# A change to a kernel

A Trainium2 kernel in Tile. Each change is traced through the code before it is run; then its result is given, and at the end why.

## The inputs

From the reference program:

~~~python
D_MODEL = 2048
BATCH = 1
SEQ = 512
DEPTH = 1
ATTN_WIDTH = D_MODEL // 2
HEAD_DIM_ATTN = 128
N_HEADS_ATTN = ATTN_WIDTH // HEAD_DIM_ATTN
DILATION_PATTERNS = ((128, 1), (512, 4), (2048, 16))
RET_WIDTH = D_MODEL // 2
N_HEADS_RET = 4
RET_V_DIM = RET_WIDTH // N_HEADS_RET
RET_QK_DIM = RET_V_DIM // 2
RET_CHUNK = 128
MIX_WIDTH = ATTN_WIDTH + RET_WIDTH
IN_SPLIT_SIZES = (ATTN_WIDTH, ATTN_WIDTH, ATTN_WIDTH, ATTN_WIDTH,
                  N_HEADS_RET * RET_QK_DIM, N_HEADS_RET * RET_QK_DIM, RET_WIDTH, RET_WIDTH)
IN_PROJ_WIDTH = sum(IN_SPLIT_SIZES)
IN_SPLIT_IDX = tuple(int(i) for i in np.cumsum(IN_SPLIT_SIZES)[:-1])
NORM_EPS = 1e-6
MASK_VALUE = -1e30
kernel_name = "hybrid_dilated_attn_retention_encoder"
_drawn_inputs = setup_inputs
def setup_inputs(seed: int = 0) -> dict:
    key = jax.random.key(seed)
    ks = jax.random.split(key, 10)
    f32 = jnp.float32
    x = jax.random.normal(ks[0], (BATCH, SEQ, D_MODEL), f32)
    c = jax.random.normal(ks[1], (BATCH, D_MODEL), f32)
    norm_gain = 1.0 + 0.02 * jax.random.normal(ks[2], (DEPTH, D_MODEL), f32)
    w_ada = 0.5 * D_MODEL ** -0.5 * jax.random.normal(ks[3], (DEPTH, D_MODEL, 3 * D_MODEL), f32)
    b_ada = 0.02 * jax.random.normal(ks[4], (DEPTH, 3 * D_MODEL), f32)
    w_in = D_MODEL ** -0.5 * jax.random.normal(ks[5], (DEPTH, D_MODEL, IN_PROJ_WIDTH), f32)
    w_out = MIX_WIDTH ** -0.5 * jax.random.normal(ks[6], (DEPTH, MIX_WIDTH, D_MODEL), f32)
    gamma = 1.0 - jnp.exp2(-5.0 - jnp.arange(N_HEADS_RET, dtype=f32))
    base_logit = jnp.log(gamma) - jnp.log1p(-gamma)
    ret_decay_logit_f = base_logit[None] + 0.1 * jax.random.normal(ks[7], (DEPTH, N_HEADS_RET), f32)
    ret_decay_logit_b = base_logit[None] + 0.1 * jax.random.normal(ks[8], (DEPTH, N_HEADS_RET), f32)
    final_gain = 1.0 + 0.02 * jax.random.normal(ks[9], (D_MODEL,), f32)
    return {"x": x, "c": c, "norm_gain": norm_gain, "w_ada": w_ada, "b_ada": b_ada,
            "w_in": w_in, "w_out": w_out, "ret_decay_logit_f": ret_decay_logit_f,
            "ret_decay_logit_b": ret_decay_logit_b, "final_gain": final_gain}
def setup_inputs(seed=0):
    import zlib
    import numpy as np
    out = dict(_drawn_inputs(seed))
    spreads = {}
    factors = {'norm_gain': 8.0, 'b_ada': 3.662, 'final_gain': 2.789}
    for name, (base, spread) in spreads.items():
        noise = np.random.default_rng([zlib.crc32(name.encode()), seed]).standard_normal(out[name].shape)
        drawn = base * np.exp(spread * noise) if base else spread * noise
        out[name] = __import__('jax').numpy.asarray(drawn.astype(out[name].dtype))
    for name, factor in factors.items():
        out[name] = (out[name] * factor).astype(out[name].dtype)
    return out
~~~

## The kernel

This version passes the check below. Parts that the changes do not touch are left out, as marked.

~~~python
import math
from contextlib import ExitStack
import concourse.bass as bass
import concourse.tile as tile
from concourse import mybir
from concourse.masks import make_identity
from concourse._compat import with_exitstack
F32 = mybir.dt.float32
F32R = mybir.dt.float32r
I32 = mybir.dt.int32
AF = mybir.ActivationFunctionType
ALU = mybir.AluOpType
AX = mybir.AxisListType
PSUM = bass.MemoryType.PSUM
P = 128
D = 2048
S = 512
NT = S // P
NK = D // P
HD = 128
N_HEADS_A = 8
RET_V = 256
EPS = 1e-6
SLOPES = [2.0 ** (-8.0 * (h + 1.0) / N_HEADS_A) for h in range(N_HEADS_A)]
SCALE = HD ** -0.5
MASK = -1e30
TW = 2 * S - P
OFF = S - P
OFF_QA, OFF_KA, OFF_VA, OFF_ZA = 0, 1024, 2048, 3072
OFF_QR, OFF_KR, OFF_VR, OFF_ZR = 4096, 4608, 5120, 6144
UC = 256
CHUNKS = [1, 2, 2, 3, 4, 4]
N_PERSIST = 2
ADA_SPAN = 0.65
TAB_SPAN = 16
WARM = 9
WARM2 = 1
LATE_AT = 7, 8
LAG = 3
RAW, WB, LOOK, LEAD, EB, YB = 3, 3, 2, 4, 1, 22
GR = 2
GATE_RATE = 0.9
N_FIRST = 13
AR = 3
@with_exitstack
def trunk_kernel(ctx, tc, x, c, norm_gain, w_ada, b_ada, w_in, w_out, dec_f, dec_b, final_gain, out):
    nc = tc.nc
    x2, o2 = x[0], out[0]
    wi, wo, wa = w_in[0], w_out[0], w_ada[0]
    const = ctx.enter_context(tc.tile_pool(name="const", bufs=1))
    wp = ctx.enter_context(tc.tile_pool(name="wp", bufs=2))
    psP = ctx.enter_context(tc.tile_pool(name="psP", bufs=4, space=PSUM))
    psA = ctx.enter_context(tc.tile_pool(name="psA", bufs=3, space=PSUM))
    psM = ctx.enter_context(tc.tile_pool(name="psM", bufs=1, space=PSUM))
    small = ctx.enter_context(tc.tile_pool(name="small", bufs=8))
    def bank(pool, nm):
        return pool.tile([P, 512], F32, tag="b", name=nm)
    turn = [0]
    def bank4(nm):
        turn[0] += 1
        return bank(psA if turn[0] % 4 else psM, nm)
    def f32(ap):
        return ap.bitcast(F32)
    def raw_tile():
        return wp.tile([P, 1024], F32, tag="raw", name="raw", bufs=RAW)
    def rsqrt_mean(dst, ss, inv_n, n):
        ms = small.tile([P, 4], F32, tag="ms", name="ms")
        nc.vector.tensor_scalar(ms[:, :n], ss, inv_n, EPS, op0=ALU.mult, op1=ALU.add)
        nc.gpsimd.tensor_tensor(dst, ms[:, :n], mhalf[:, :n], op=ALU.pow)
    def mm3(o, lh, ll, rh, rl, start, stop, swap=False):
        nc.tensor.matmul(o, lh, rh, start=start, stop=False, skip_group_check=True)
        for a, b in ((ll, rh), (lh, rl)) if swap else ((lh, rl), (ll, rh)):
            nc.tensor.matmul(o, a, b, start=False, stop=stop and b is (rl if swap else rh), skip_group_check=True)
    c_row = const.tile([NK, P], F32, name="c_row")
    hp_scope = ExitStack()
    hp = hp_scope.enter_context(tc.tile_pool(name="hp", bufs=1, side="right"))
    hh = [hp.tile([P, S], F32R, name=f"hh{k}") for k in range(NK)]
    groups = [range(sum(CHUNKS[:i]), sum(CHUNKS[: i + 1])) for i in range(len(CHUNKS))]
    xt_tiles = {i: hp.tile([P, len(g), S], F32, tag=f"g{i}", name=f"xT{i}") for i, g in enumerate(groups) if i}
    xT = {k: xt_tiles[i][:, k - groups[i][0], :] for i in xt_tiles for k in groups[i]}
    hl = [None] * NK
    xn_scope = ExitStack()
    aap = xn_scope.enter_context(tc.tile_pool(name="aap", bufs=2, side="right"))
    x_scope = ExitStack()
    xp = x_scope.enter_context(tc.tile_pool(name="xp", bufs=1, side="right"))
    raw0 = []
    bg_row = const.tile([48, P], F32, name="bg_row")
    for n in range(4):
        raw = aap.tile([P, 1024], F32, tag="araw" if n < AR else "aacc", name="araw", bufs=AR if n < AR else None)
        rv = raw.rearrange("p (a b f) -> p a b f", a=4, b=2)
        for b in range(2):
            nc.sync.dma_start(
                rv[:, :, b],
                wa[n * 4 * P : (n + 1) * 4 * P, b * D : b * D + P].rearrange("(a p) f -> p a f", p=P),
            )
            if n + b == 0:
                nc.sync.dma_start(c_row, c.rearrange("b (k p) -> (b k) p", p=P))
        raw0.append(rv)
        if n == 1:
            nc.sync.dma_start(bg_row[0:32, :], b_ada[:, 0 : 2 * D].rearrange("b (k p) -> (b k) p", p=P))
            nc.sync.dma_start(bg_row[32:48, :], norm_gain.rearrange("b (k p) -> (b k) p", p=P))
    ssx = const.tile([P, NT, 2], F32, name="ssx")
    rsx = const.tile([P, NT], F32, name="rsx")
    xn = []
    for t in range(NT):
        xt = xp.tile([P, D], F32, name=f"xt{t}")
        for h in range(2):
            hs = slice(h * 1024, (h + 1) * 1024)
            nc.sync.dma_start(xt[:, hs], x2[t * P : (t + 1) * P, hs])
        xn.append(xt)
    ident = const.tile([P, P], F32, name="ident")
    make_identity(nc, ident)
    ones = const.tile([P, P], F32, name="ones")
    nc.gpsimd.memset(ones, 1.0)
    mhalf = const.tile([P, 4], F32, name="mhalf")
    nc.gpsimd.memset(mhalf, -0.5)
    mln2 = const.tile([P, 1], F32, name="mln2")
    nc.gpsimd.memset(mln2, -math.log(2.0))
    ps0 = bank(psM, "ps0")
    nc.tensor.transpose(ps0[:, 0:NK], c_row, ident[0:NK, 0:NK])
    ct = const.tile([P, NK], F32, name="ct")
    ce = const.tile([P, NK], F32, name="ce")
# ... lines 123 to 126 left out
    av = const.tile([P, NK], F32, name="av")
    sv = const.tile([P, NK], F32, name="sv")
    md = const.tile([P, 2 * NK], F32, name="md")
    pin = tc.keep_in_program_order
    marks = {}
    def after(ins, ref):
        tc.add_manual_dep(
            ins.ins,
            ref.ins.name,
            mybir.DependencyInfo(mybir.DependencyClass.NoSync, mybir.DependencyReason.DATA),
            reason="after",
        )
    def make_h(k, nk, k_first):
        tmp = aap.tile([P, S], F32, tag="ht", name="ht", bufs=4)
        a, b = av[:, k : k + 1], sv[:, k : k + 1]
        nc.scalar.activation(hh[k], xT[k], AF.Identity, scale=a, bias=b)
        if k_first == 1:
            nc.vector.tensor_scalar(tmp, xT[k], a, b, op0=ALU.mult, op1=ALU.add)
        else:
            nc.scalar.activation(tmp, xT[k], AF.Identity, scale=a, bias=b)
        tmps[k] = tmp
    def make_hl(k, nk, k_first):
        if k == k_first:
            i = [g[0] for g in groups].index(k)
            new = hp.tile([P, nk, S], F32R, tag=f"g{i}", name=f"hl{k}")
            for j in range(nk):
                hl[k + j] = new[:, j, :]
        nc.vector.tensor_tensor(hl[k], tmps[k], f32(hh[k]), op=ALU.subtract)
    tmps = {}
    def h_pieces(k0, nk):
        return [(lambda f=f, k=k: f(k, nk, k0)) for f in (make_h, make_hl) for k in range(k0, k0 + nk)]
    def ada_pieces(k0, nk):
        n = nk * P
        acc = aap.tile([P, 2, 4 * P], F32, tag="aacc", name="aacc")
        npc = max(1, 1024 // (2 * n))
        raws = {}
        def load(kr):
            raw = aap.tile([P, 1024], F32, tag="araw", name="araw", bufs=AR)
            rv = raw[:, : npc * 2 * n].rearrange("p (a b f) -> p a b f", a=npc, b=2)
            src = wa[kr * P : (kr + npc) * P, 0 : 2 * D].rearrange(
                "(a p) (b f) -> p a b f", p=P, b=2
            )[:, :, :, k0 * P : k0 * P + n]
            if npc == 1:
                nc.sync.dma_start(rv[:, 0], src[:, 0])
            else:
                for b in range(2):
                    nc.sync.dma_start(rv[:, :, b], src[:, :, b])
            raws[kr] = rv
# ... lines 175 to 188 left out
        def sums():
# ... lines 190 to 203 left out
            for b in range(2):
# ... lines 205 to 210 left out
                for j in range(nk):
                    junk = aap.tile([P, P], F32, tag="junk", name="junk")
# ... lines 213 to 220 left out
        def step(i):
            if i >= AR:
                add(krs[i - AR])
            if i < len(krs):
                load(krs[i])
        return (
            [(lambda i=i: step(i)) for i in range(len(krs) + AR)]
            + [sums]
            + h_pieces(k0, nk)
        )
    nc.tensor.transpose(ps0[:, 64:112], bg_row, ident[0:48, 0:48])
    bg = const.tile([P, 48], F32, name="bg")
    nc.vector.tensor_copy(bg, ps0[:, 64:112])
    nc.vector.tensor_scalar_add(bg[:, 16:32], bg[:, 16:32], 1.0)
    acc0 = [aap.tile([P, 2 * P], F32, tag="acc0", name="acc0") for _ in range(2)]
    for k in range(NK):
        rv, c1 = raw0[k // 4][:, k % 4], ct[:, k : k + 1]
        if k < 2:
            nc.vector.tensor_scalar_mul(acc0[k], rv, c1)
        else:
            nc.vector.scalar_tensor_tensor(acc0[k % 2], rv, c1, acc0[k % 2], op0=ALU.mult, op1=ALU.add)
    rsb = aap.tile([P, S], F32, name="rsb", bufs=1)
    def sums0():
        psa = bank(psA, "psa")
        for i in range(2):
            for b in range(2):
                nc.tensor.matmul(
                    psa[:, b : b + 1], acc0[i][:, b * P : (b + 1) * P], ones[:, 0:1],
                    start=i + b == 0, stop=i == 1, skip_group_check=True,
                )
        return psa
    def shift_scale0(psa):
        nc.vector.tensor_tensor(sv[:, 0:1], psa[:, 0:1], bg[:, 0:1], op=ALU.add)
        nc.vector.tensor_tensor(av[:, 0:1], psa[:, 1:2], bg[:, NK : NK + 1], op=ALU.add)
        nc.vector.tensor_tensor(av[:, 0:1], av[:, 0:1], bg[:, 32:33], op=ALU.mult)
    def squares(t, h):
        sq = xp.tile([P, 1024], F32, tag="sq", name="sq")
        v = xn[t][:, h * 1024 : (h + 1) * 1024]
        marks["sq"] = pin(nc.scalar.activation(sq, v, AF.Square, accum_out=ssx[:, t, h : h + 1]))
    mss = {}
    def half_root(t):
        ms = mss[t] = small.tile([P, 2], F32, tag="ms2", name="ms2", bufs=2)
        pin(nc.vector.tensor_scalar(ms[:, 0:1], ssx[:, t, 0:1], 1.0 / D, EPS, op0=ALU.mult, op1=ALU.add))
    def roots(t):
        if t not in mss:
            half_root(t)
        ms = mss[t]
        pin(
            nc.vector.scalar_tensor_tensor(
                ms[:, 1:2], ssx[:, t, 1:2], 1.0 / D, ms[:, 0:1], op0=ALU.mult, op1=ALU.add
            )
        )
        nc.gpsimd.tensor_tensor(rsx[:, t : t + 1], ms[:, 1:2], mhalf[:, 0:1], op=ALU.pow)
    dgs = {}
    psbs = {}
    def diagonal(t):
        dg = dgs[t] = xp.tile([P, P], F32, tag="dg", name="dg", bufs=2)
        marks["dg"] = pin(nc.vector.tensor_scalar_mul(dg, ident, rsx[:, t : t + 1]))
    def spread(t):
        psb = bank(psA, "psb")[:, 0:P]
        pin(nc.tensor.matmul(psb, ones, dgs[t], start=True, stop=True))
        psbs[t] = psb
    def spread_out(t):
        pin(nc.vector.tensor_copy(rsb[:, t * P : (t + 1) * P], psbs[t]))
    psx = {}
    def turned(t, b):
        ps = psx[t, b] = bank(psP, "psx")
        for j in range(b == 0, 4):
            k = 4 * b + j
            pin(nc.tensor.transpose(ps[:, j * P : (j + 1) * P], xn[t][:, k * P : (k + 1) * P], ident))
    def turned_scaled(t, b):
        ps = psx[t, b] = bank(psP, "psx")
        for j in range(4):
            k = 4 * b + j
            pin(
                nc.tensor.matmul(
                    ps[:, j * P : (j + 1) * P], xn[t][:, k * P : (k + 1) * P], dgs[t], start=True, stop=True
                )
            )
    def pieces(b):
        for i, g in enumerate(groups):
            lo, hi = max(g[0], 4 * b), min(g[-1] + 1, 4 * b + 4)
            if i and lo < hi:
                yield i, g, lo, hi
    def evacuated(t, b):
        for i, g, lo, hi in pieces(b):
            dst = xt_tiles[i][:, lo - g[0] : hi - g[0], t * P : (t + 1) * P]
            src = psx[t, b][:, (lo - 4 * b) * P : (hi - 4 * b) * P].rearrange("p (k f) -> p k f", k=hi - lo)
            pin(nc.scalar.copy(dst, src))
    def scaled(t, b):
        rt = rsb[:, t * P : (t + 1) * P].rearrange("p (a f) -> p a f", a=1)
        for i, g, lo, hi in pieces(b):
            dst = xt_tiles[i][:, lo - g[0] : hi - g[0], t * P : (t + 1) * P]
            src = psx[t, b][:, (lo - 4 * b) * P : (hi - 4 * b) * P].rearrange("p (k f) -> p k f", k=hi - lo)
            pin(nc.vector.tensor_tensor(dst, src, rt.to_broadcast([P, hi - lo, P]), op=ALU.mult))
    def k0_part(t):
        o = psk3[:, 0:P] if t == 3 else psk[:, t * P : (t + 1) * P]
        pin(nc.tensor.matmul(o, xn[t][:, 0:P], dgs[t], start=True, stop=True))
    hl[0] = hp.tile([P, 1, S], F32R, tag="g0", name="hl0")[:, 0, :]
    tmp0 = aap.tile([P, S], F32, tag="ht", name="ht", bufs=4)
    def h0_sum(cols, src):
        a, b = av[:, 0:1], sv[:, 0:1]
        marks["hh"] = pin(nc.scalar.activation(hh[0][:, cols], src, AF.Identity, scale=a, bias=b))
        pin(nc.vector.tensor_scalar(tmp0[:, cols], src, a, b, op0=ALU.mult, op1=ALU.add))
    def h0_low(cols):
        marks["hl"] = pin(nc.vector.tensor_tensor(hl[0][:, cols], tmp0[:, cols], f32(hh[0][:, cols]), op=ALU.subtract))
    for _ in range(WARM):
        pin(nc.tensor.matmul(ps0[:, 128:256], ones, ident, start=True, stop=True))
    turned(0, 0)
    turned(0, 1)
    for _ in range(WARM2):
        pin(nc.tensor.matmul(ps0[:, 128:256], ones, ident, start=True, stop=True))
    turned(0, 3)
    for t in range(2):
        squares(t, 0)
        squares(t, 1)
    roots(0)
    psa = sums0()
    psk = bank(psA, "psk")
    diagonal(0)
    shift_scale0(psa)
    spread(0)
    k0_part(0)
    spread_out(0)
    for t in range(2):
        turned_scaled(t, 2)
        evacuated(t, 2)
        squares(t + 2, 0)
        squares(t + 2, 1)
        scaled(t, 0)
        turned(t + 1, 0)
        half_root(t + 1)
        scaled(t, 1)
        turned(t + 1, 1)
        roots(t + 1)
        scaled(t, 3)
        if t == 0:
            turned(1, 3)
        diagonal(t + 1)
        if t == 1:
            half_root(3)
        spread(t + 1)
        k0_part(t + 1)
        spread_out(t + 1)
    marks["conv1"] = [marks["sq"]]
    psk3 = bank(psM, "psk3")
    turned_scaled(2, 2)
    turned_scaled(2, 3)
    roots(3)
    scaled(2, 0)
    turned(3, 0)
    diagonal(3)
    marks["conv1"].append(marks["dg"])
    k0_part(3)
    A, B = slice(0, 3 * P), slice(3 * P, S)
    evacuated(2, 2)
    h0_sum(A, psk[:, A])
    scaled(2, 1)
    turned(3, 1)
    h0_sum(B, psk3[:, 0:P])
    h0_low(A)
    h0_low(B)
    spread(3)
    turned(3, 2)
    evacuated(2, 3)
    turned(3, 3)
    spread_out(3)
    scaled(3, 0)
    scaled(3, 1)
    late = [lambda b=b: scaled(3, b) for b in (2, 3)]
    x_scope.close()
    dlt = const.tile([P, TW], F32, name="dlt")
    lcn = const.tile([P, TW], F32, name="lcn")
    lg = const.tile([P, 8], F32, name="lg")
    nlg = const.tile([P, 8], F32, name="nlg")
    def table_pieces(scratch):
        V = nc.vector
# ... lines 398 to 400 left out
        def p0():
            nc.gpsimd.iota(ti, pattern=[[1, TW]], base=-OFF, channel_multiplier=-1)
            V.tensor_copy(dlt, ti)
            nc.scalar.activation(lcn, dlt, AF.Abs)
        def p1():
            V.tensor_single_scalar(t2, lcn, 256.0, op=ALU.is_le)
            V.tensor_single_scalar(lcn, lcn, 64.0, op=ALU.is_le)
        def p2():
            V.tensor_single_scalar(ti, ti, 15, op=ALU.bitwise_and)
            V.scalar_tensor_tensor(lcn, ti, 0.0, lcn, op0=ALU.is_equal, op1=ALU.add)
        def p3():
            V.tensor_single_scalar(ti, ti, 3, op=ALU.bitwise_and)
            V.scalar_tensor_tensor(t2, ti, 0.0, t2, op0=ALU.is_equal, op1=ALU.mult)
        def p4():
            V.tensor_tensor(lcn, lcn, t2, op=ALU.add)
            V.tensor_scalar(t2, lcn, 2.0, math.log(2.0), op0=ALU.is_equal, op1=ALU.mult)
        def p5():
            V.tensor_scalar(tf, lcn, 3.0, math.log(3.0), op0=ALU.is_equal, op1=ALU.mult)
            V.tensor_tensor(t2, t2, tf, op=ALU.add)
        def p6():
            V.tensor_scalar(tf, lcn, 0.0, MASK, op0=ALU.is_equal, op1=ALU.mult)
            V.tensor_tensor(lcn, t2, tf, op=ALU.add)
        def p7():
            dec = pools["w"].tile([P, 8], F32, name="dec")
            nc.sync.dma_start(dec[:, 0:4], dec_f[0:1, :].to_broadcast([P, 4]))
            nc.sync.dma_start(dec[:, 4:8], dec_b[0:1, :].to_broadcast([P, 4]))
            e8 = small.tile([P, 8], F32, tag="e8", name="e8", bufs=1)
            z8 = small.tile([P, 8], F32, tag="z8", name="z8", bufs=1)
            q8 = small.tile([P, 8], F32, tag="q8", name="q8", bufs=1)
# ... lines 430 to 444 left out
    yp = ctx.enter_context(tc.tile_pool(name="yp", bufs=YB))
    ytiles = [None] * NK
    def y_new(k):
        ytiles[k] = yp.tile([P, S], F32, tag="y", name=f"y{k}")
        return ytiles[k]
    queue = []
    pending = []
    hold_queue = False
    def conv(src, n):
        hi = wp.tile([P, 512], F32R, tag="whi", name="whi", bufs=WB)
        lo = wp.tile([P, 512], F32R, tag="wlo", name="wlo", bufs=WB)
# ... lines 456 to 459 left out
        c1 = nc.scalar.copy(dh, src)
# ... lines 461 to 473 left out
        def ld():
            if "raw" not in st:
                raw = raw_tile()
                rv = raw[:, : nk * m * UC].rearrange("p (k f) -> p k f", k=nk)
                nc.sync.dma_start(
                    rv,
                    wi[k0 * P : (k0 + nk) * P, lo_c : lo_c + m * UC].rearrange("(k p) f -> p k f", p=P),
                )
                st["raw"] = rv
        def cv(j):
            off = (c0s[j] - lo_c) // UC
            if nk == 1:
                if off // 2 not in st:
                    a, b = off // 2 * 512, min(off // 2 * 512 + 512, m * UC)
                    st[off // 2] = conv(st["raw"][:, 0, a:b], b - a)
                w = st[off // 2]
                o = off % 2 * UC
                return w[0][:, o : o + UC], w[1][:, o : o + UC]
            return conv(st["raw"][:, :, off * UC : (off + 1) * UC], nk * UC)
        return [(ld, lambda j=j: cv(j)) for j in range(m)]
    def run_queue():
        while queue:
            f = queue.pop(0)
            if f is None:
                return
            f()
    loaded = []
    def feed(item):
        if item is not None:
            if item["load"]:
                item["load"]()
            loaded.append(item)
        if len(loaded) > (LEAD if item is not None else 0):
            it = loaded.pop(0)
            pending.append((it, it["conv"]()))
        if len(pending) > (LOOK if item is not None else 0):
            flush_one()
    def flush_one():
        item, wt = pending.pop(0)
        item["mm"](wt)
        if not hold_queue:
            run_queue()
    def flush():
        while loaded or pending:
            feed(None)
    def unit_items(mode, c0, k0, nk, pss, start, stop, post, cvf=None):
        items = []
        hold = {}
# ... lines 522 to 524 left out
            def ld(a=a):
                m = min(4, nk - a)
                raw = raw_tile()
                nc.sync.dma_start(
                    raw[:, : m * UC].rearrange("p (k f) -> p k f", k=m),
                    wi[(k0 + a) * P : (k0 + a + m) * P, c0 : c0 + UC].rearrange(
                        "(k p) f -> p k f", p=P
                    ),
                )
                hold["raw", a] = raw
            def cv(a=a, kk=kk):
                return conv(hold["raw", a // 4 * 4][:, (a % 4) * UC : (a % 4 + len(kk)) * UC], len(kk) * UC)
# ... lines 537 to 564 left out
    cur = {}
    def split(hi, lo, src, scale=1.0):
        nc.scalar.activation(hi, src, AF.Copy, scale=scale)
        if scale == 1.0:
            nc.vector.tensor_tensor(lo, src, f32(hi), op=ALU.subtract)
        else:
            nc.vector.scalar_tensor_tensor(lo, src, scale, f32(hi), op0=ALU.mult, op1=ALU.subtract)
    def ev_split(key, scale, g):
        def ev(srcs):
            for i in range(2):
                h = pools["w"].tile([P, 512], F32R, tag=f"{key}h{i}", name=f"{key}h{i}", bufs=1)
                l = pools["w"].tile([P, 512], F32R, tag=f"{key}l{i}", name=f"{key}l{i}", bufs=1)
                split(h, l, srcs[i], scale)
                cur[f"{key}h{i}", g], cur[f"{key}l{i}", g] = h, l
        return ev
    spare = {}
    def ev_v(g, alt=False):
        def ev(srcs):
            if alt:
                if "v" not in spare:
                    spare["v"] = [yp.tile([P, 512], F32R, tag="y", name=f"vx{i}") for i in range(4)]
                h, l = spare["v"][:2], spare["v"][2:]
            else:
                h = [pools["w"].tile([P, 512], F32R, tag=f"vh{i}", name=f"vh{i}", bufs=1) for i in range(2)]
                l = [pools["w"].tile([P, 512], F32R, tag=f"vl{i}", name=f"vl{i}", bufs=1) for i in range(2)]
            for i in range(2):
                split(h[i], l[i], srcs[i])
            cur["vh", g], cur["vl", g] = h, l
        return ev
    def vpart(v, j, es=slice(0, UC)):
        return v[j // 2][:, j % 2 * UC : (j % 2 + 1) * UC][:, es]
    def ev_z(g, alt=False):
        def ev(srcs):
            if alt and "g" not in spare:
                spare["g"] = [yp.tile([P, 512], F32, tag="y", name=f"gx{i}") for i in range(2)]
            for i in range(2):
                if alt:
                    s = spare["g"][i]
                else:
                    s = pools["w"].tile([P, 512], F32, tag=f"g{i}", name=f"g{i}", bufs=1)
                e = pools["w"].tile([P, 512], F32, tag="e", name="e", bufs=EB)
# ... lines 606 to 612 left out
    def pair_units(g):
        return {
            "q": ("T", OFF_QA + g * UC, ev_split("q", SCALE, g)),
            "k": ("T", OFF_KA + g * UC, ev_split("k", 1.0, g)),
            "v": ("N", OFF_VA + g * UC, ev_v(g)),
            "z": ("T", OFF_ZA + g * UC, ev_z(g)),
        }
    def attention(hd, i2):
        st = {}
        def begin():
            for n in ("qh", "ql", "kh", "kl", "g"):
                st[n] = cur[f"{n}{i2}", hd // 2]
            st["vh"], st["vl"] = cur["vh", hd // 2], cur["vl", hd // 2]
            wk = pools["w"]
            ad = wk.tile([P, TW], F32, tag="tab", name="ad", bufs=1)
            nc.scalar.activation(ad, dlt, AF.Abs, scale=SLOPES[hd])
            nc.vector.tensor_tensor(ad, lcn, ad, op=ALU.subtract)
            st["ad"] = ad
            st["pth"] = wk.tile([P, NT, S], F32R, tag="pth", name="pth", bufs=1)
            st["ptl"] = wk.tile([P, NT, S], F32R, tag="ptl", name="ptl", bufs=1)
        def scores(tiles):
            wk = pools["w"]
            pts = []
            for i in tiles:
# ... lines 637 to 639 left out
                pt = wk.tile([P, S], F32, tag="p", name="pt", bufs=2)
                nm = small.tile([P, 1], F32, tag="nm", name="nm")
                den = small.tile([P, 1], F32, tag="den", name="den")
# ... lines 643 to 651 left out
        def trans():
            for i, (pt, den) in st["p"]:
                qs = slice(i * P, (i + 1) * P)
                tp_ = bank4("tp")
                for j in range(NT):
                    nc.tensor.transpose(tp_[:, j * P : (j + 1) * P], pt[:, j * P : (j + 1) * P], ident)
                tv = tp_.rearrange("p (j t) -> p j t", j=NT)
                nc.scalar.copy(st["pth"][:, :, qs], tv)
                nc.vector.tensor_tensor(
                    st["ptl"][:, :, qs], tv, f32(st["pth"][:, :, qs]), op=ALU.subtract
                )
        def pv():
            op = bank4("op")
            es = slice(i2 * P, (i2 + 1) * P)
            for j in range(NT):
                mm3(
                    op, vpart(st["vh"], j, es), vpart(st["vl"], j, es),
                    st["pth"][:, j, :], st["ptl"][:, j, :], j == 0, j == NT - 1,
                )
            nc.vector.tensor_tensor(y_new(hd), op, st["g"], op=ALU.mult)
# ... lines 672 to 675 left out
    def retention(r, i2):
        st = {}
        def begin():
# ... lines 679 to 682 left out
            dt = wk.tile([P, TW], F32, tag="tab", name="dt", bufs=1)
# ... lines 684 to 690 left out
            st["pth"] = wk.tile([P, NT, S], F32R, tag="pth", name="pth", bufs=1)
            st["ptl"] = wk.tile([P, NT, S], F32R, tag="ptl", name="ptl", bufs=1)
            st["ss"] = small.tile([P, 4], F32, tag="ss", name="ss")
            st["ops"] = []
        def scores(tiles):
            wk = pools["w"]
            for j in tiles:
                js = slice(j * P, (j + 1) * P)
                sp = bank4("sp")
                mm3(sp, st["kh"][:, js], st["kl"][:, js], st["qh"], st["ql"], True, True)
                pt = wk.tile([P, S], F32, tag="p", name="pt", bufs=2)
                nc.vector.tensor_tensor(pt, sp, st["dt"][:, OFF - P * j : OFF - P * j + S], op=ALU.mult)
                nc.scalar.copy(st["pth"][:, j, :], pt)
                nc.vector.tensor_tensor(st["ptl"][:, j, :], pt, f32(st["pth"][:, j, :]), op=ALU.subtract)
        def pv(b):
# ... lines 706 to 715 left out
            for i in (2 * b, 2 * b + 1):
                o = op[:, (i % 2) * RET_V : (i % 2 + 1) * RET_V]
                sc = pools["w"].tile([P, RET_V], F32, tag="yn", name="sc", bufs=2)
                nc.scalar.activation(sc, o, AF.Square, accum_out=st["ss"][:, i : i + 1])
            if b == 1:
                st["rs"] = small.tile([P, 4], F32, tag="rs", name="rs")
                rsqrt_mean(st["rs"], st["ss"], 1.0 / RET_V, 4)
        def fin():
            tps = [bank4("tp") for _ in range(2)]
            for i in range(NT):
                o = st["ops"][i // 2][:, (i % 2) * RET_V : (i % 2 + 1) * RET_V]
                gsrc = cur[f"g{i // 2}", 20 + r][:, (i % 2) * RET_V : (i % 2 + 1) * RET_V]
                yn = pools["w"].tile([P, RET_V], F32, tag="yn", name="yn", bufs=2)
# ... lines 729 to 746 left out
    def heads(g):
        return attention(2 * g, 0) + attention(2 * g + 1, 1)
    pu = [pair_units(g) for g in range(4)]
    ph1 = [pu[g][n] for g in range(4) for n in "qkvz"][:N_FIRST]
    NU = len(ph1)
# ... lines 752 to 755 left out
    GROUPS = [[0], [1]] + [list(range(i, NU, 4)) for i in (2, 3, 4, 5)]
    ORDER = [u for g in GROUPS for u in g]
    for u in range(N_PERSIST, NU):
        accs[u] = [yp.tile([P, 512], F32, tag="y", name=f"acc{u}_{i}") for i in range(2)]
    wk_scope = ExitStack()
    k0 = 0
    agenda = {}
    fed = 0
    for i, f in zip(LATE_AT, late):
        agenda.setdefault(i, []).append(f)
    def plan(fs, start, span):
        for i, f in enumerate(fs):
            agenda.setdefault(start + (i * span) // len(fs), []).append(f)
    def open_wk():
        xn_scope.close()
        pools["w"] = wk_scope.enter_context(tc.tile_pool(name="wk", bufs=1))
        tabs = pools["w"].tile([P, NT * S], F32, tag="pth", name="tabs", bufs=1)
        plan(table_pieces(tabs), fed + 1, TAB_SPAN)
    def feed_next(item):
        nonlocal fed
        feed(item)
        fed += 1
        for f in agenda.pop(fed - 1, ()):
            f()
    for ci, nk in enumerate(CHUNKS):
        lastc = ci == len(CHUNKS) - 1
        items = []
        order = ORDER
        if (len(CHUNKS) - 1 - ci) % 2:
            order = order[::-1]
        if lastc:
# ... lines 787 to 841 left out
    def gate_pieces(h):
        st = {}
        gs = slice(2 * D + h * 512, 2 * D + (h + 1) * 512)
        def load(kr):
            raws[h * NK + kr] = pools["w"].tile([P, 512], F32, tag="graw", name="graw", bufs=GR)
            nc.sync.dma_start(raws[h * NK + kr], wa[kr * P : (kr + 1) * P, gs])
        def add(kr):
            raw = raws[h * NK + kr]
            if kr == 0:
                st["acc"] = pools["w"].tile([P, 512], F32, tag="gacc", name="gacc", bufs=1)
                nc.vector.tensor_scalar_mul(st["acc"], raw, ct[:, 0:1])
            else:
                nc.vector.scalar_tensor_tensor(
                    st["acc"], raw, ct[:, kr : kr + 1], st["acc"], op0=ALU.mult, op1=ALU.add
                )
        def total():
            row = pools["w"].tile([1, 512], F32, tag="grow", name="grow", bufs=1)
            nc.sync.dma_start(row, b_ada[0:1, gs])
            ps = bank4("psg")[0:1, :]
            nc.tensor.matmul(ps, ones[:, 0:1], st["acc"], start=True, stop=True)
            nc.vector.tensor_tensor(row, row, ps, op=ALU.add)
            nc.sync.dma_start(grow_d[0:1, h * 512 : (h + 1) * 512], row)
        return load, add, total
    dramp = ctx.enter_context(tc.tile_pool(name="dramp", bufs=1, space=bass.MemoryType.DRAM))
    grow_d = dramp.tile([1, D], F32, name="grow_d")
# ... lines 867 to 870 left out
        def step(n=n):
            if n >= GR:
                gp[(n - GR) // NK][1]((n - GR) % NK)
            if n < 4 * NK:
                gp[n // NK][0](n % NK)
# ... lines 876 to 880 left out
    def some_gate(due):
        gcount[0] += 1
        while gate and (due is None or gcount[0] * GATE_RATE >= n_gate - len(gate)):
            f = gate.pop(0)
            if f is not None:
                f()
            if due is not None:
                break
    held = []
    def whole(mode, c0, post):
        def pss():
            while len(held) > 1:
                f = queue.pop(0)
                if f is not None:
                    f()
            held.append(c0)
            return [bank(psP, "pp") for _ in range(2)]
        for it in unit_items(mode, c0, 0, NK, pss, True, True, post):
            feed_next(it)
            if c0 >= OFF_QR:
                some_gate(True)
    def run_unit(unit, after=()):
        mode, c0, ev = unit
        def post(ps):
            def evac():
                ev(ps)
                held.pop(0)
            queue.append(evac)
            queue.extend(after)
        whole(mode, c0, post)
# ... lines 911 to 915 left out
    rv = [("N", OFF_VR + i * UC, ev_v(20 + i, i % 2 == 1)) for i in range(4)]
# ... lines 917 to 930 left out
    def out_items(c0, n, pss, post):
# ... lines 932 to 936 left out
            def ld(kk=kk):
                raw = raw_tile()
                nc.sync.dma_start(
                    raw.rearrange("p (k f) -> p k f", k=per),
                    wo[kk[0] * P : (kk[0] + per) * P, c0 : c0 + n].rearrange("(k p) f -> p k f", p=P),
                )
                hold["raw", kk[0]] = raw
            def cv(kk=kk):
                return conv(hold["raw", kk[0] // per * per][:, (kk[0] % per) * n : (kk[0] % per) * n + 512], 512)
# ... lines 946 to 961 left out
        return items
    def post_g(dg, outs):
        for t in range(NT):
            queue.extend([lambda t=t: finish(t, dg * 512, 512, outs[t], dg), None])
    def ysplit(k):
        nc.scalar.copy(yh[k], ytiles[k])
        nc.vector.tensor_tensor(yl[k], ytiles[k], f32(yh[k]), op=ALU.subtract)
# ... lines 969 to 978 left out
    opA = ctx.enter_context(tc.tile_pool(name="opA", bufs=1, side="right"))
    for k in range(NK):
        hi = opA.tile([P, S], F32R, name=f"yh{k}")
        lo = opA.tile([P, S], F32R, name=f"yl{k}")
# ... lines 983 to 988 left out
    def first(wt):
        mm_first(wt)
        yh[0], yl[0] = y0
# ... lines 992 to 1005 left out
    opB = ctx.enter_context(tc.tile_pool(name="opB", bufs=1))
    res = []
    for t in range(NT):
        res.append(opB.tile([P, D], F32, name=f"res{t}"))
    fbc = opB.tile([P, D], F32, name="fbc")
    gbc = opB.tile([P, D], F32, name="gbc")
    ssf = opB.tile([P, NT, 5], F32, name="ssf")
    sst = opB.tile([P, NT], F32, name="sst")
    rsf = opB.tile([P, NT], F32, name="rsf")
    def columns(g):
        cs = slice(g * 512, (g + 1) * 512)
        fg = final_gain.rearrange("(a d) -> a d", a=1)
        return (
            [lambda: nc.sync.dma_start(gbc[:, cs], grow_d[0:1, cs].to_broadcast([P, 512]))]
            + [lambda t=t: nc.sync.dma_start(res[t][:, cs], x2[t * P : (t + 1) * P, cs]) for t in range(NT)]
            + [lambda: nc.sync.dma_start(fbc[:, cs], fg[0:1, cs].to_broadcast([P, 512]))]
        )
    def finish(t, c0, n, ps, slot):
        cs = slice(c0, c0 + n)
        tmp = opB.tile([P, 512], F32, tag="otmp", name="otmp", bufs=2)
# ... lines 1026 to 1037 left out
        if slot == 4:
            ms = small.tile([P, 4], F32, tag="ms", name="ms")
# ... lines 1040 to 1044 left out
    def store(t):
        for j in range(4):
            v = res[t][:, j * 512 : (j + 1) * 512]
            if j == 1:
                nc.scalar.activation(v, v, AF.Copy, scale=rsf[:, t : t + 1])
            else:
                nc.vector.tensor_scalar_mul(v, v, rsf[:, t : t + 1])
            (nc.scalar if j % 2 else nc.sync).dma_start(o2[t * P : (t + 1) * P, j * 512 : (j + 1) * 512], v)
    def run_items(items, side):
        done = 0
        for n, it in enumerate(items):
            feed(it)
            upto = min(len(side), (len(side) * (n + 1) + len(items) - 1) // len(items))
            for f in side[done:upto]:
                f()
            done = upto
    side = [lambda k=k: ysplit(k) for k in [*range(ny, NK), 0]] + columns(0)
    def last_load(k, i):
# ... lines 1063 to 1069 left out
        raw = hold_ll["raw"]
        hi = yp.tile([P, 512], F32R, tag="y", name="lhi")
        lo = yp.tile([P, 512], F32R, tag="y", name="llo")
# ... lines 1073 to 1080 left out
    for dg in (1, 2):
# ... lines 1082 to 1089 left out
    def halves():
        b = [bank4("po") for _ in range(2)]
        return [(b[t // 2][:, (t % 2) * 256 : (t % 2 + 1) * 256], t % 2 == 0) for t in range(NT)]
    def post3(outs):
        for t in range(NT):
            queue.extend([lambda t=t: finish(t, 1536, 256, outs[t], 3), None])
# ... lines 1096 to 1101 left out
        ps = bank(psP, "po")[:, :256]
# ... lines 1103 to 1107 left out
_INS = ["x", "c", "norm_gain", "w_ada", "b_ada", "w_in", "w_out",
        "ret_decay_logit_f", "ret_decay_logit_b", "final_gain"]
def kernel(**inputs):
# ... lines 1111 to 1117 left out
    for name in _INS:
        a = _np.ascontiguousarray(inputs[name])
        arrays[f"in_{name}_dram"] = a
        args.append(nc.dram_tensor(f"in_{name}_dram", a.shape, _mybir.dt.from_np(a.dtype), kind="ExternalInput").ap())
    args.append(nc.dram_tensor("out_0_dram", (1, S, D), F32, kind="ExternalOutput").ap())
# ... lines 1123 to 1127 left out
~~~

## The check

Each version is built for the chip and then run in the instruction-level simulator with its race detector on. The run must end, and the outputs must be finite and agree with the reference within bounds. A version can fail by a data race, a semaphore race, a deadlock, NaN or inf, wrong values, a read of memory that it has not written, or a refusal by the build. The simulator fills memory that was never written with NaN and refuses most reads of bytes that still belong to an earlier tile. Tile gives a tile its slot at its first write; tiles of one tag take their slots in the order in which the code first writes them, while other ready work may be reordered; a deadlock over slots is found when the kernel is built.

## Change 1, to the kernel above

~~~diff
--- before.py
+++ after.py
@@ -33,15 +33,13 @@
 N_PERSIST = 2
 ADA_SPAN = 0.65
 TAB_SPAN = 16
-WARM = 9
-WARM2 = 1
-LATE_AT = 7, 8
+WARM = 6
 LAG = 3
-RAW, WB, LOOK, LEAD, EB, YB = 3, 3, 2, 4, 1, 22
+RAW, RAW1, WB, LOOK, LEAD, LEAD1, EB, YB = 3, 3, 3, 2, 4, 8, 1, 22
 GR = 2
 GATE_RATE = 0.9
 N_FIRST = 13
-AR = 3
+AR = 6
 @with_exitstack
 def trunk_kernel(ctx, tc, x, c, norm_gain, w_ada, b_ada, w_in, w_out, dec_f, dec_b, final_gain, out):
     nc = tc.nc
@@ -61,7 +59,11 @@
         return bank(psA if turn[0] % 4 else psM, nm)
     def f32(ap):
         return ap.bitcast(F32)
+    early = {"on": True, "n": 0}
     def raw_tile():
+        early["n"] += 1
+        if early["on"] and early["n"] % 2 == 0:
+            return aap.tile([P, 1024], F32, tag="raw1", name="raw1", bufs=RAW1)
         return wp.tile([P, 1024], F32, tag="raw", name="raw", bufs=RAW)
     def rsqrt_mean(dst, ss, inv_n, n):
         ms = small.tile([P, 4], F32, tag="ms", name="ms")
@@ -83,31 +85,29 @@
     aap = xn_scope.enter_context(tc.tile_pool(name="aap", bufs=2, side="right"))
     x_scope = ExitStack()
     xp = x_scope.enter_context(tc.tile_pool(name="xp", bufs=1, side="right"))
-    raw0 = []
     bg_row = const.tile([48, P], F32, name="bg_row")
-    for n in range(4):
-        raw = aap.tile([P, 1024], F32, tag="araw" if n < AR else "aacc", name="araw", bufs=AR if n < AR else None)
-        rv = raw.rearrange("p (a b f) -> p a b f", a=4, b=2)
-        for b in range(2):
-            nc.sync.dma_start(
-                rv[:, :, b],
-                wa[n * 4 * P : (n + 1) * 4 * P, b * D : b * D + P].rearrange("(a p) f -> p a f", p=P),
-            )
-            if n + b == 0:
-                nc.sync.dma_start(c_row, c.rearrange("b (k p) -> (b k) p", p=P))
-        raw0.append(rv)
-        if n == 1:
-            nc.sync.dma_start(bg_row[0:32, :], b_ada[:, 0 : 2 * D].rearrange("b (k p) -> (b k) p", p=P))
-            nc.sync.dma_start(bg_row[32:48, :], norm_gain.rearrange("b (k p) -> (b k) p", p=P))
+    raw0 = [xp.tile([P, NK, P], F32, name=f"raw0{b}") for b in range(2)]
+    xn = [xp.tile([P, D], F32, name=f"xt{t}") for t in range(NT)]
+    def load0(q, b, i):
+        q.dma_start(
+            raw0[b][:, i * 8 : (i + 1) * 8],
+            wa[i * 8 * P : (i + 1) * 8 * P, b * D : b * D + P].rearrange("(a p) f -> p a f", p=P),
+        )
+    def load_x(q, t):
+        q.dma_start(xn[t], x2[t * P : (t + 1) * P, :])
+    nc.sync.dma_start(c_row, c.rearrange("b (k p) -> (b k) p", p=P))
+    load_x(nc.scalar, 0)
+    load0(nc.sync, 0, 0)
+    load_x(nc.scalar, 2)
+    load0(nc.sync, 1, 0)
+    load0(nc.scalar, 0, 1)
+    nc.gpsimd.dma_start(bg_row[0:32, :], b_ada[:, 0 : 2 * D].rearrange("b (k p) -> (b k) p", p=P))
+    nc.gpsimd.dma_start(bg_row[32:48, :], norm_gain.rearrange("b (k p) -> (b k) p", p=P))
+    load_x(nc.sync, 1)
+    load_x(nc.sync, 3)
+    load0(nc.sync, 1, 1)
     ssx = const.tile([P, NT, 2], F32, name="ssx")
     rsx = const.tile([P, NT], F32, name="rsx")
-    xn = []
-    for t in range(NT):
-        xt = xp.tile([P, D], F32, name=f"xt{t}")
-        for h in range(2):
-            hs = slice(h * 1024, (h + 1) * 1024)
-            nc.sync.dma_start(xt[:, hs], x2[t * P : (t + 1) * P, hs])
-        xn.append(xt)
     ident = const.tile([P, P], F32, name="ident")
     make_identity(nc, ident)
     ones = const.tile([P, P], F32, name="ones")
@@ -232,90 +232,53 @@
     bg = const.tile([P, 48], F32, name="bg")
     nc.vector.tensor_copy(bg, ps0[:, 64:112])
     nc.vector.tensor_scalar_add(bg[:, 16:32], bg[:, 16:32], 1.0)
-    acc0 = [aap.tile([P, 2 * P], F32, tag="acc0", name="acc0") for _ in range(2)]
-    for k in range(NK):
-        rv, c1 = raw0[k // 4][:, k % 4], ct[:, k : k + 1]
-        if k < 2:
-            nc.vector.tensor_scalar_mul(acc0[k], rv, c1)
-        else:
-            nc.vector.scalar_tensor_tensor(acc0[k % 2], rv, c1, acc0[k % 2], op0=ALU.mult, op1=ALU.add)
-    rsb = aap.tile([P, S], F32, name="rsb", bufs=1)
-    def sums0():
-        psa = bank(psA, "psa")
-        for i in range(2):
-            for b in range(2):
+    psa = bank(psA, "psa")
+    psk = bank(psA, "psk")
+    def sums0(b, i):
+        for a in range(8 * i, 8 * i + 8):
+            pin(
                 nc.tensor.matmul(
-                    psa[:, b : b + 1], acc0[i][:, b * P : (b + 1) * P], ones[:, 0:1],
-                    start=i + b == 0, stop=i == 1, skip_group_check=True,
+                    psa[:, b : b + 1], raw0[b][:, a, :], ct[:, a : a + 1],
+                    start=a + b == 0, stop=a == NK - 1, skip_group_check=True,
                 )
-        return psa
-    def shift_scale0(psa):
-        nc.vector.tensor_tensor(sv[:, 0:1], psa[:, 0:1], bg[:, 0:1], op=ALU.add)
-        nc.vector.tensor_tensor(av[:, 0:1], psa[:, 1:2], bg[:, NK : NK + 1], op=ALU.add)
-        nc.vector.tensor_tensor(av[:, 0:1], av[:, 0:1], bg[:, 32:33], op=ALU.mult)
-    def squares(t, h):
-        sq = xp.tile([P, 1024], F32, tag="sq", name="sq")
-        v = xn[t][:, h * 1024 : (h + 1) * 1024]
-        marks["sq"] = pin(nc.scalar.activation(sq, v, AF.Square, accum_out=ssx[:, t, h : h + 1]))
-    mss = {}
-    def half_root(t):
-        ms = mss[t] = small.tile([P, 2], F32, tag="ms2", name="ms2", bufs=2)
-        pin(nc.vector.tensor_scalar(ms[:, 0:1], ssx[:, t, 0:1], 1.0 / D, EPS, op0=ALU.mult, op1=ALU.add))
-    def roots(t):
-        if t not in mss:
-            half_root(t)
-        ms = mss[t]
+            )
+    def shift_scale0():
+        pin(nc.vector.tensor_tensor(sv[:, 0:1], psa[:, 0:1], bg[:, 0:1], op=ALU.add))
+        pin(nc.vector.tensor_tensor(av[:, 0:1], psa[:, 1:2], bg[:, NK : NK + 1], op=ALU.add))
+        pin(nc.vector.tensor_tensor(av[:, 0:1], av[:, 0:1], bg[:, 32:33], op=ALU.mult))
+    def squares(t):
+        sa = aap.tile([P, 1024], F32, tag="raw1", name="sqa", bufs=RAW1)
+        sd = aap.tile([P, 1024], F32, tag="aacc", name="sqd")
+        marks["sq"] = pin(nc.scalar.activation(sa, xn[t][:, 0:1024], AF.Square, accum_out=ssx[:, t, 0:1]))
+        v = xn[t][:, 1024:2048]
+        pin(nc.vector.tensor_tensor_reduce(sd, v, v, 1.0 / D, EPS, ALU.mult, ALU.add, ssx[:, t, 1:2]))
+        ms = small.tile([P, 1], F32, tag="ms1", name="ms1", bufs=2)
         pin(
             nc.vector.scalar_tensor_tensor(
-                ms[:, 1:2], ssx[:, t, 1:2], 1.0 / D, ms[:, 0:1], op0=ALU.mult, op1=ALU.add
+                ms, ssx[:, t, 0:1], 1.0 / D, ssx[:, t, 1:2], op0=ALU.mult, op1=ALU.add
             )
         )
-        nc.gpsimd.tensor_tensor(rsx[:, t : t + 1], ms[:, 1:2], mhalf[:, 0:1], op=ALU.pow)
-    dgs = {}
-    psbs = {}
-    def diagonal(t):
-        dg = dgs[t] = xp.tile([P, P], F32, tag="dg", name="dg", bufs=2)
-        marks["dg"] = pin(nc.vector.tensor_scalar_mul(dg, ident, rsx[:, t : t + 1]))
-    def spread(t):
-        psb = bank(psA, "psb")[:, 0:P]
-        pin(nc.tensor.matmul(psb, ones, dgs[t], start=True, stop=True))
-        psbs[t] = psb
-    def spread_out(t):
-        pin(nc.vector.tensor_copy(rsb[:, t * P : (t + 1) * P], psbs[t]))
+        nc.gpsimd.tensor_tensor(rsx[:, t : t + 1], ms, mhalf[:, 0:1], op=ALU.pow)
+    def scaled(t, a, b):
+        v = xn[t][:, a:b]
+        marks["sc"] = pin(nc.vector.tensor_scalar_mul(v, v, rsx[:, t : t + 1]))
     psx = {}
-    def turned(t, b):
+    def k0_part(t):
+        o = psk3[:, 0:P] if t == 3 else psk[:, t * P : (t + 1) * P]
+        pin(nc.tensor.transpose(o, xn[t][:, 0:P], ident))
+    def turned(t, b, pin=pin):
         ps = psx[t, b] = bank(psP, "psx")
         for j in range(b == 0, 4):
             k = 4 * b + j
             pin(nc.tensor.transpose(ps[:, j * P : (j + 1) * P], xn[t][:, k * P : (k + 1) * P], ident))
-    def turned_scaled(t, b):
-        ps = psx[t, b] = bank(psP, "psx")
-        for j in range(4):
-            k = 4 * b + j
-            pin(
-                nc.tensor.matmul(
-                    ps[:, j * P : (j + 1) * P], xn[t][:, k * P : (k + 1) * P], dgs[t], start=True, stop=True
-                )
-            )
-    def pieces(b):
+    def evacuated(t, b, eng):
         for i, g in enumerate(groups):
             lo, hi = max(g[0], 4 * b), min(g[-1] + 1, 4 * b + 4)
             if i and lo < hi:
-                yield i, g, lo, hi
-    def evacuated(t, b):
-        for i, g, lo, hi in pieces(b):
-            dst = xt_tiles[i][:, lo - g[0] : hi - g[0], t * P : (t + 1) * P]
-            src = psx[t, b][:, (lo - 4 * b) * P : (hi - 4 * b) * P].rearrange("p (k f) -> p k f", k=hi - lo)
-            pin(nc.scalar.copy(dst, src))
-    def scaled(t, b):
-        rt = rsb[:, t * P : (t + 1) * P].rearrange("p (a f) -> p a f", a=1)
-        for i, g, lo, hi in pieces(b):
-            dst = xt_tiles[i][:, lo - g[0] : hi - g[0], t * P : (t + 1) * P]
-            src = psx[t, b][:, (lo - 4 * b) * P : (hi - 4 * b) * P].rearrange("p (k f) -> p k f", k=hi - lo)
-            pin(nc.vector.tensor_tensor(dst, src, rt.to_broadcast([P, hi - lo, P]), op=ALU.mult))
-    def k0_part(t):
-        o = psk3[:, 0:P] if t == 3 else psk[:, t * P : (t + 1) * P]
-        pin(nc.tensor.matmul(o, xn[t][:, 0:P], dgs[t], start=True, stop=True))
+                dst = xt_tiles[i][:, lo - g[0] : hi - g[0], t * P : (t + 1) * P]
+                src = psx[t, b][:, (lo - 4 * b) * P : (hi - 4 * b) * P].rearrange("p (k f) -> p k f", k=hi - lo)
+                pin(eng(dst, src))
+    act, dve = nc.scalar.copy, nc.vector.tensor_copy
     hl[0] = hp.tile([P, 1, S], F32R, tag="g0", name="hl0")[:, 0, :]
     tmp0 = aap.tile([P, S], F32, tag="ht", name="ht", bufs=4)
     def h0_sum(cols, src):
@@ -324,70 +287,42 @@
         pin(nc.vector.tensor_scalar(tmp0[:, cols], src, a, b, op0=ALU.mult, op1=ALU.add))
     def h0_low(cols):
         marks["hl"] = pin(nc.vector.tensor_tensor(hl[0][:, cols], tmp0[:, cols], f32(hh[0][:, cols]), op=ALU.subtract))
-    for _ in range(WARM):
-        pin(nc.tensor.matmul(ps0[:, 128:256], ones, ident, start=True, stop=True))
-    turned(0, 0)
-    turned(0, 1)
-    for _ in range(WARM2):
-        pin(nc.tensor.matmul(ps0[:, 128:256], ones, ident, start=True, stop=True))
-    turned(0, 3)
-    for t in range(2):
-        squares(t, 0)
-        squares(t, 1)
-    roots(0)
-    psa = sums0()
-    psk = bank(psA, "psk")
-    diagonal(0)
-    shift_scale0(psa)
-    spread(0)
-    k0_part(0)
-    spread_out(0)
-    for t in range(2):
-        turned_scaled(t, 2)
-        evacuated(t, 2)
-        squares(t + 2, 0)
-        squares(t + 2, 1)
-        scaled(t, 0)
-        turned(t + 1, 0)
-        half_root(t + 1)
-        scaled(t, 1)
-        turned(t + 1, 1)
-        roots(t + 1)
-        scaled(t, 3)
-        if t == 0:
-            turned(1, 3)
-        diagonal(t + 1)
-        if t == 1:
-            half_root(3)
-        spread(t + 1)
-        k0_part(t + 1)
-        spread_out(t + 1)
-    marks["conv1"] = [marks["sq"]]
-    psk3 = bank(psM, "psk3")
-    turned_scaled(2, 2)
-    turned_scaled(2, 3)
-    roots(3)
-    scaled(2, 0)
-    turned(3, 0)
-    diagonal(3)
-    marks["conv1"].append(marks["dg"])
-    k0_part(3)
+    sums0(0, 0)
+    sums0(1, 0)
+    for t in range(NT):
+        squares(t)
+        if t == 3:
+            for _ in range(WARM):
+                pin(nc.tensor.matmul(ps0[:, 128:256], ones, ident, start=True, stop=True))
+            psk3 = bank(psM, "psk3")
+            sums0(0, 1)
+        scaled(t, 0, P)
+        k0_part(t)
+        if t == 3:
+            break
+        scaled(t, P, 1024)
+        turned(t, 0)
+        turned(t, 1)
+        evacuated(t, 0, dve)
+        scaled(t, 1024, D)
+        evacuated(t, 1, act)
+        turned(t, 2)
+        turned(t, 3)
+        evacuated(t, 2, act)
+        evacuated(t, 3, act)
+    marks["conv1"] = [marks["sq"], marks["sc"]]
+    sums0(1, 1)
+    shift_scale0()
     A, B = slice(0, 3 * P), slice(3 * P, S)
-    evacuated(2, 2)
     h0_sum(A, psk[:, A])
-    scaled(2, 1)
-    turned(3, 1)
     h0_sum(B, psk3[:, 0:P])
     h0_low(A)
     h0_low(B)
-    spread(3)
-    turned(3, 2)
-    evacuated(2, 3)
-    turned(3, 3)
-    spread_out(3)
-    scaled(3, 0)
-    scaled(3, 1)
-    late = [lambda b=b: scaled(3, b) for b in (2, 3)]
+    scaled(3, P, 1024)
+    scaled(3, 1024, D)
+    for b in range(4):
+        turned(3, b, lambda ins: ins)
+    late = [lambda b=b: evacuated(3, b, act if b % 2 else dve) for b in range(4)]
     x_scope.close()
     dlt = const.tile([P, TW], F32, name="dlt")
     lcn = const.tile([P, TW], F32, name="lcn")
@@ -503,11 +438,16 @@
             if item["load"]:
                 item["load"]()
             loaded.append(item)
-        if len(loaded) > (LEAD if item is not None else 0):
+        lead = LEAD1 if early["on"] else LEAD
+        while len(loaded) > (lead if item is not None else 0):
             it = loaded.pop(0)
             pending.append((it, it["conv"]()))
-        if len(pending) > (LOOK if item is not None else 0):
+            if item is None:
+                break
+        while len(pending) > (LOOK if item is not None else 0):
             flush_one()
+            if item is None:
+                break
     def flush_one():
         item, wt = pending.pop(0)
         item["mm"](wt)
@@ -761,8 +701,8 @@
     k0 = 0
     agenda = {}
     fed = 0
-    for i, f in zip(LATE_AT, late):
-        agenda.setdefault(i, []).append(f)
+    for i, f in enumerate(late):
+        agenda.setdefault(LEAD1 + LOOK + i, []).append(f)
     def plan(fs, start, span):
         for i, f in enumerate(fs):
             agenda.setdefault(start + (i * span) // len(fs), []).append(f)
@@ -779,6 +719,7 @@
             f()
     for ci, nk in enumerate(CHUNKS):
         lastc = ci == len(CHUNKS) - 1
+        early["on"] = ci < len(CHUNKS) - 2
         items = []
         order = ORDER
         if (len(CHUNKS) - 1 - ci) % 2:
~~~

### Trace

1. Hunks in diff order.
 - Constants: `WARM2` and `LATE_AT` go; `RAW1` = 3 and `LEAD1` = 8 arrive; `AR` becomes 6.
 - `raw_tile` alternates tag `raw` (`wp`) with tag `raw1` (`aap`) while `early["on"]`.
 - First loads: `raw0` is two tiles [128,16,128] in `xp`; `xn` is loaded whole; the sync, scalar and gpsimd queues are used.
 - `acc0`, `rsb`, `dg` and `sq` go. `sums0` runs on TensorE into `psa`. `squares` puts half of each row on ScalarE and half on VectorE. `scaled` scales `xn` in place; `turned` transposes the result.
 - The schedule is rewritten; `late` becomes four evacuations of t = 3, at agenda 10 to 13.
 - `feed` uses `lead` and `while` loops; `early["on"]` turns off at `ci` = 4.

2. Are all bytes of the first loads written? `load0` is called for (b,i) = (0,0), (1,0), (0,1), (1,1), each covering `i*8:(i+1)*8` of 16 blocks. `load_x` is called for 0, 2, 1, 3. The source rows i*1024 to i*1024+1023, viewed "(a p) f -> p a f", give [128,8,128], the destination shape. `bg_row` gets rows 0:32 and 32:48, all 48. Every destination is SBUF and no dtype changes, so all three queues are legal. Fully written.

3. `sums0` accumulates over a = 0..15 with lhsT `raw0[b][:, a, :]` (K=128, M=128) and rhs `ct[:, a:a+1]` (N=1). Row p of block a is d = a*128+p, matching `c_row`'s "(b k) p". Could column 1 inherit stale bits or wipe column 0? `start=a + b == 0` is true only for b=0, a=0, the first matmul in the bank. The Trainium skill states that such a start clears the written bits of the whole bank on the quadrants touched, and that a later matmul overwrites where the bit is clear. Column 1 at a=0 therefore overwrites, then adds. The pinned calls run (0,0), (1,0), (0,1), (1,1); no second start hits `psa`. `shift_scale0` follows all 32 and reads columns 0 and 1. It closes.

4. PSUM slots. `psA` has 3, with `psa` and `psk` taking two. `psM` has one: `ps0`, then `psk3`. The last writes of `ps0` are the six warm matmuls at t == 3, issued before `k0_part(3)` first writes `psk3`; its other readers, such as the `bg` copy, were traced earlier and depend on none of `psk3`. No cycle. `k0_part` reads `psk3` only at t = 3, after the assignment.

5. `psP` has four slots. At t=0 `turned(0,0..3)` takes all four. `turned(1,0)` waits for `evacuated(0, 0, dve)`. VectorE's pinned order at t=0 is reduce, combine, scale 0:128, scale 128:1024, evacuate b=0, scale 1024:2048. TensorE's `turned(0,0)` and `turned(0,1)` need only scale 128:1024; `turned(0,2)` needs the last scale, which needs `turned(0,0)`. All arrows run forward. At t=2 the four banks are again evacuated, and t=3 fills them. The matmuls that follow may wait for these banks, but each `late` copy reads only what its transposes wrote.

6. Evacuated ranges. For b=0 the pieces are k 1..2 and k 3; `turned` skips j=0, and columns 0:128 of that bank are not read. For b=1 they are 4 and 5..7; b=2 gives 8..11; b=3 gives 12..15. Thus k = 1..15 is covered for t=0..2 at once and t=3 later.

7. Does `make_h` for k=1 read t=3 columns before `late[0]` writes them? Each `late[i]` is traced at agenda 10+i; previously only b=2 and b=3 were late, and b=0 was done up front. For chunk 1, `ada_pieces(1, 2)` yields 8+6 steps, one sum and four h pieces, 19 in all. Where the list is planned lies in left-out lines. The first chunk-1 matmul is flushed at feed 13+10 = 23, so indices 11 to 22 could hold the h pieces; an early plan could put them before 10, and then unwritten columns would be read. The printed lines do not decide; this stays the main risk.

8. `squares`. `sa` is [128,1024] in tag `raw1`, and `sd` is [128,1024] in tag `aacc`, whose usual tile is [128,2,512], also 4096 bytes. The reduce gives sum(v*v)/D + EPS over the upper half, and the next instruction adds the lower half times 1/D. Power -0.5 then gives the rsqrt; the epsilon is added once. Both reduce inputs are the same SBUF slice, so the quadrant hang named by the Trainium skill cannot arise. GpSimd reads only SBUF.

9. In-place scaling: does any square read scaled data? `squares(t)` precedes every `scaled(t, ...)`, and source and destination coincide exactly. The slices 0:128, 128:1024 and 1024:2048 cover each row once, and transposes follow their slice. For t=3 the remaining two scales precede the unpinned `turned(3, b)`, whose reads are tracked dependencies. Hence `rsb` and the diagonals are not needed.

10. Space while `xp` is open. const about 10,016; small about 1,500; wp 12,288+6,144+6,144 = 24,576; hp 32,768+32,768 = 65,536; aap: araw 24,576, aacc 8,192, raw1 12,288, ht 8,192, junk 1,024 = 54,272; xp 16,384+32,768 = 49,152. Sum about 205,052 bytes against about 212,800: roughly 7.6 KiB spare. Afterwards `yp` (45,056) takes less than `xp`. It fits on the printed tiles.

11. Lead of 8 with six raw slots. When nine items precede the first conv, a seventh load among them would wait for a slot whose reader, conv 1, is traced later. Conv 1 needs only load 1, so it proceeds. At `ci` = 4 the first feed can convert five and flush five, with up to seven pending against WB = 3. Conv 4 then waits for the matmul of conv 1, which needs nothing from conv 4. No cycle. `raw1` stops at `ci` = 4; the line that puts `open_wk`, which closes `aap`, on the agenda is left out, but tiles loaded through it are converted by the drain early in chunk 4.

12. `AR` = 6: step i adds range i-6, then loads range i, so at most six `araw` tiles are live, matching `bufs=AR`. `marks["conv1"]` again holds one ScalarE and one VectorE instruction, both issued before the first conv.

13. Weighing: sums, banks, slots and space all close. The riskiest new access is `make_h` on t=3 columns of k=1..2, whose writer moved to agenda 10; the matmul at feed 23 leaves room for the right order, but no printed line fixes the plan. No fault is certain, so the forecast is a pass, with an unwritten read as the alternative.

Verdict before the run: it passes the check (chance of passing: 66 in 100).

### Result

The version passed the check.

## Why change 1 passed

A near version deadlocked:

~~~text
DeadlockException: Deadlock detected!
Tile araw_401 (needed by I-402, InstDMACopy from kernel.py::173) is waiting for a slot of tag 'araw' (without tag= or offset=, a tile's tag is its name) of pool 'aap' (bufs=6); all of that tag's slots are held by araw_379, araw_382, araw_385, araw_390, araw_393, araw_396.
Tile psk3_285 (needed by I-295, InstMatmult from kernel.py::268) is waiting for a slot of tag 'b' of pool 'psM' (bufs=1); all of that tag's slots are held by ps0_135.
[cut]
~~~

From that version to this one:

~~~diff
--- before.py
+++ after.py
@@ -293,4 +293,6 @@
         squares(t)
         if t == 3:
+            for _ in range(WARM):
+                pin(nc.tensor.matmul(ps0[:, 128:256], ones, ident, start=True, stop=True))
             psk3 = bank(psM, "psk3")
             sums0(0, 1)
@@ -311,6 +313,4 @@
     marks["conv1"] = [marks["sq"], marks["sc"]]
     sums0(1, 1)
-    for _ in range(WARM):
-        pin(nc.tensor.matmul(ps0[:, 128:256], ones, ident, start=True, stop=True))
     shift_scale0()
     A, B = slice(0, 3 * P), slice(3 * P, S)
~~~

The place most easily broken was the single slot of `psM`, which `ps0` holds and `psk3` takes next. In the passing version the warm matmuls, `pin(nc.tensor.matmul(ps0[:, 128:256], ones, ident, start=True, stop=True))`, stand before `psk3 = bank(psM, "psk3")` and before `k0_part(3)`, the first write of `psk3`. TensorE's pinned order therefore finishes every pinned use of `ps0` before a pinned instruction asks for its slot.

In the near version those matmuls followed `sums0(1, 1)`, after `k0_part(3)`. The transpose writing `psk3` needed the slot of `ps0`; the slot could be released only after the warm matmuls; and those were pinned behind that transpose. The message reports the wait itself: `psk3_285`, needed by the matmul I-295, waits for a slot of tag 'b' of 'psM', held by `ps0_135`. The wait on 'araw' is likely a consequence, but the instructions that read and free those tiles stand in left-out lines, and the cut message does not name that link.

The deciding rule, that a slot is freed only after all accessors of its tile, comes from Tile's release rule, with the order coming from the code's `pin` calls.

On a chip. No chip run of this version is shown, and a pass in the simulator leaves that open.

The trace in hindsight. Step 4 decided it: it named the six warm matmuls as the last writes of `ps0`, before `k0_part(3)` first writes `psk3`, which is what the near version lacked.

Step 7 is not false but ranked another place, `make_h` against `late[0]`, as the main risk; it rested on left-out planning lines. The pass settles that doubt for the checker's schedule, and the space and lead doubts of steps 10 and 11 as well. Step 11 also rested on the left-out line that puts `open_wk`, which closes `aap`, on the agenda.

To carry over. When pinned instructions on one engine use two tiles that share a one-slot tag, check that every pinned use of the first tile is written before the first write of the second.
